# A change to a kernel

A Trainium2 kernel in raw Bass. Each change is traced through the code before it is run; then its result is given, and at the end why.

## The inputs

From the reference program:

~~~python
D_MODEL = 2048
BATCH = 1
SEQ = 256
DEPTH = 1
D_INNER_A = 3 * D_MODEL // 2
HEAD_DIM_A = 64
N_HEADS_A = D_INNER_A // HEAD_DIM_A
N_GROUPS_A = 8
HEADS_PER_GROUP = N_HEADS_A // N_GROUPS_A
D_STATE_A = 128
CONV_A = 4
CHUNK = 256
CONV_DIM_A = D_INNER_A + 2 * N_GROUPS_A * D_STATE_A
D_S5 = D_MODEL // 2
S5_GROUP = 16
N_GROUPS_S5 = D_S5 // S5_GROUP
S5_STATE = 64
D_FF = 256 * ((8 * D_MODEL // 3 + 255) // 256)
CONV_FFN = 3
EPS = 1e-6
DT_MIN = 1e-3
DT_MAX = 1e-1
EIG_MAX = -1e-4
IN_COLS = D_INNER_A + CONV_DIM_A + N_HEADS_A + D_S5 + 2 * D_MODEL
kernel_name = "hybrid_ssd_s5_gated_convffn"
~~~

The reference program's inputs, by name, type and shape:

~~~text
x: float32 [1, 256, 2048]
norm_mix_w: float32 [1, 2048]
w_in: float32 [1, 2048, 13360]
conv_a_w: float32 [1, 4, 5120]
conv_a_b: float32 [1, 5120]
dt_bias: float32 [1, 48]
a_log: float32 [1, 48]
d_a: float32 [1, 48]
norm_a_w: float32 [1, 3072]
w_proj_a: float32 [1, 3072, 2048]
s5_lam_re: float32 [1, 64, 64]
s5_lam_im: float32 [1, 64, 64]
s5_log_dt: float32 [1, 64]
s5_b_re: float32 [1, 64, 64, 16]
s5_b_im: float32 [1, 64, 64, 16]
s5_c_re: float32 [1, 64, 16, 64]
s5_c_im: float32 [1, 64, 16, 64]
s5_d: float32 [1, 1024]
w_s5_glu: float32 [1, 1024, 4096]
w_out: float32 [1, 2048, 2048]
norm_ffn_w: float32 [1, 2048]
w_up: float32 [1, 2048, 11264]
conv_ffn_w: float32 [1, 3, 11264]
conv_ffn_b: float32 [1, 11264]
w_down: float32 [1, 5632, 2048]
norm_final_w: float32 [2048]
~~~

## The kernel

This version passes the check below. Parts that the changes do not touch are left out, as marked.

~~~python
import math
from contextlib import ExitStack
import numpy as np
import concourse.bass as bass
from concourse import mybir
F32, F32R, I32 = mybir.dt.float32, mybir.dt.float32r, mybir.dt.int32
ALU, ACTF = mybir.AluOpType, mybir.ActivationFunctionType
ds = bass.ds
P = 128
L = 256
D_MODEL, D_INNER, D_S5, D_FF = 2048, 3072, 1024, 5632
HEADS, GROUPS = 48, 8
# ... lines 13 to 17 left out
KT = D_MODEL // P
S5T = 32
RING = 4
UNIT = 4 * 256
ML = L + P
# ... lines 23 to 34 stand in the diff
_at = 0
for _n, _w in (("norm_mix", 16), ("norm_ffn", 16), ("norm_final", 16), ("norm_a", 24), ("d_a", 24),
               ("conv_a_w", 160), ("conv_a_b", 40), ("conv_f_w", 264), ("conv_f_b", 88), ("s5_d", 8)):
    PARM[_n] = _at
    _at += _w
# ... lines 40 to 47 stand in the diff
class Tally:
    def __init__(self, eng, sem):
        self.eng, self.sem, self.n, self.i, self.per, self.start = eng, sem, 0, None, 0, 0
    def enter(self, i, per, first=0):
        self.i, self.per, self.first, self.start = i, per, first, self.n
    def leave(self, turns):
        assert self.n - self.start == self.per, f"{self.n - self.start} steps in a turn, not {self.per}"
        self.i, self.n = None, self.start + (turns - self.first) * self.per
    def begun(self, ins):
        ins.then_inc(self.sem, 1)
        self.n += 1
    def hold(self, but=0):
        n = self.n - but
        self.eng.wait_ge(self.sem, n if self.i is None else self.i * self.per + (n - self.first * self.per))
# ... lines 62 to 64 left out
def build_program(nc, a, out):
    ctx = ExitStack()
    with ctx:
        base = nc.sbuf_base + -nc.sbuf_base % 64
        room = nc.sbuf_usable_end - base
        K = 1024
        def at(name, shape, dt, off):
            size = 4 * math.prod(shape[1:])
            assert off + size <= room, (name, off, size, room)
            return nc.alloc_sbuf_tensor_at(name, shape, dt, offset=base + off)
        raw = at("raw", [P, RING, UNIT], F32, 0)
        whi = at("whi", [P, RING, UNIT], F32R, 16 * K)
        wlo = at("wlo", [P, RING, UNIT], F32R, 32 * K)
        act16 = at("act16", [P, KT, 2 * L], F32R, 48 * K)
# ... lines 79 to 82 left out
        ff = at("ff", [P, 60, 2 * L], F32R, 48 * K)
# ... lines 84 to 116 left out
        mask = at("mask", [P, ML], F32, W + 16896)
        mask_in = at("mask_in", [P, ML], F32, W + 18432)
        ident = at("ident", [P, P], F32, W + 19968)
        dtt = at("dtt", [P, 2, HEADS], F32, W + 20480)
        dtx, dte, dtd = (at(n, [P, P], F32, 126 * K + k * 512) for k, n in enumerate(("dtx", "dte", "dtd")))
# ... lines 122 to 127 stand in the diff
        hw = at("hw", [P, 2, L], F32, 189 * K)
        hsum = at("hsum", [P, 2, L], F32, C)
        fsum = at("fsum", [P, 2, 2, L], F32, C)
        tsum = at("tsum", [P, 2, L], F32, C + 2048)
        bst = at("bst", [P, L], F32, C + 2048)
# ... lines 133 to 135 left out
        sq = at("sq", [P, 2, L], F32, 185 * K)
# ... lines 137 to 139 left out
        ones = at("ones", [P, P], F32, C + 9856)
# ... lines 141 to 151 left out
        SUM_T, ROOT_T = psum[:, 4:6, 0:1], psum[:, 6, 0:L]
# ... lines 153 to 155 left out
        def sem(name):
            return ctx.enter_context(nc.semaphore(name))
        x_in, w_in = [[sem(f"{n}{k}") for k in range(4)] for n in ("x_in", "w_in")]
        parm_in, s5_in, h_in, out_done, scr_w = map(sem, ("parm_in", "s5_in", "h_in", "out_done", "scr_w"))
        dec_in = [sem("dec_in0"), sem("dec_in1")]
        hi_ready, lo_ready, unit_used, hsum_ready, sum_ready = map(
# ... lines 162 to 166 left out
        xsq_ready, sq_ready, sqacc_ready, ns_ready, rs_ready, v_ready, vhi_ready, vlo_ready = map(
# ... lines 168 to 170 left out
        wdt_in, wdt_ready, dts_ready, dt_half, dt_sum, dt_scaled = map(
            sem, ("wdt_in", "wdt_ready", "dts_ready", "dt_half", "dt_sum", "dt_scaled"))
        s5_square, s5_inv, s5p_ready, u_ready, iota_ready, angm_ready = map(
            sem, ("s5_square", "s5_inv", "s5p_ready", "u_ready", "iota_ready", "angm_ready"))
        ubs_ready, ncz_ready, bu_used, modulus_ready = map(
            sem, ("ubs_ready", "ncz_ready", "bu_used", "modulus_ready"))
        th_ready, sincos, bu_ready, ang_ready, tab_ready, x5_ready, y5_ready, cz_ready, y5_out, y5_gelu, y5_hi, y5_lo = map(
            sem, ("th_ready", "sincos", "bu_ready", "ang_ready", "tab_ready", "x5_ready", "y5_ready", "cz_ready",
                  "y5_out", "y5_gelu", "y5_hi", "y5_lo"))
        tap_ready = sem("tap_ready")
        z_done, conv_done, xbc_done, staged, cb_ready, xp_ready, scan_ready, exp_ready, m_ready, y_ready = map(
            sem, ("z_done", "conv_done", "xbc_done", "staged", "cb_ready", "xp_ready", "scan_ready", "exp_ready",
                  "m_ready", "y_ready"))
        half_hi, half_lo = sem("half_hi"), sem("half_lo")
        ns_free, late_sum, late_h = map(sem, ("ns_free", "late_sum", "late_h"))
        ident_ready, sum_t_ready, root_ready, inv_ready, row_ready = map(
            sem, ("ident_ready", "sum_t_ready", "root_ready", "inv_ready", "row_ready"))
        ysum_ready, yz_ready, ysq_ready, yns_ready, yrs_ready, yv_ready, yhi_ready, ylo_ready = map(
            sem, ("ysum_ready", "yz_ready", "ysq_ready", "yns_ready", "yrs_ready", "yv_ready", "yhi_ready", "ylo_ready"))
        ga_sig, gb_sig, glu_sig, m_sum, m_hi, m_lo, conv2_done, silu2_done, f_sum, f_hi, f_lo = map(
            sem, ("ga_sig", "gb_sig", "glu_sig", "m_sum", "m_hi", "m_lo", "conv2_done", "silu2_done", "f_sum",
# ... lines 192 to 204 stand in the diff
            return psum[:, b:b + 2, :]
        def merged(t, c):
            at_c = t % 2 * L
            return gates[:, t // 2 + 4 * c, :, at_c:at_c + L]
        @block.sync
        def _(sp):
            def up_write(c):
                sp.wait_ge(up_free, c + 1)
                for q in range(4):
                    sp.dma_start(blocks_at[:, :, q, :].rearrange("j p x -> p j x"),
                                 flat[32 * q:32 * q + 32, :, :, :, :].rearrange("p j s t b -> p j (s t b)")
                                 ).then_inc(up_written, 16)
            def up_fetch(c):
                sp.wait_ge(up_written, c * 64 + 64)
                sp.dma_start(quad[:, :, :, :, :].rearrange("p q s t b -> p (q s t b)"),
                             blocks_at.rearrange("j p q x -> (j p) (q x)")).then_inc(up_read, 16)
            for c in range(4):
                sp.dma_start(xin[:, 4 * c:4 * c + 4, :], a["x"][:, 4 * c:4 * c + 4, :]).then_inc(x_in[c], 16)
                sp.dma_start(raw[:, c, :], a["w_u"][c]).then_inc(w_in[c], 16)
# ... lines 224 to 231 left out
            for name in list(PHASES)[1:]:
                groups, quads, per = PHASES[name]
# ... lines 234 to 236 left out
                if name == "up":
                    w = a["w_up"].rearrange("(c g q) p (h n) -> c q h p g n", g=2, q=quads, h=2)
                    def up_units(i):
                        for j in range(4 * quads):
                            n, c, q, half = UNIT0[name] + j, j // (2 * quads), j % (2 * quads) // 2, j % 2
                            sp.wait_ge(lo_ready, i * (4 * quads) + (n - RING + 1))
                            sp.dma_start(raw[:, n % RING, :].rearrange("p (g n) -> p g n", g=2),
                                         w[ds(i * 2 + c, 1), q, half].rearrange("o p g n -> (o p) g n")
                                         ).then_inc(w_in[n % RING], 16)
# ... lines 246 to 254 left out
                    continue
                if name in TOKEN_MAJOR:
                    w = a["w_" + name].rearrange("(c g q) p (h n) -> c q h p g n", g=2, q=quads, h=2)
                    for j in range(groups * quads):
                        n, c, q, half = UNIT0[name] + j, j // (2 * quads), j % (2 * quads) // 2, j % 2
                        sp.wait_ge(lo_ready, n - RING + 1)
# ... lines 261 to 277 stand in the diff
                        n = UNIT0[name] + j
                        sp.wait_ge(lo_ready, i * (per * quads) + (n - RING + 1))
                        at_j = 4 + j if name == "u" else j
                        sp.dma_start(raw[:, n % RING, :],
                                     a["w_" + name][ds(i * (per * quads) + at_j, 1), :, :]
                                     .rearrange("o p n -> (o p) n")).then_inc(w_in[n % RING], 16)
                        if name == "u" and 2 <= j < 10:
                            if j == 2:
                                sp.wait_ge(const_ready, 3)
                            r, g = (j - 2) // 2, j % 2
                            row = 32 * r + 16 * g
                            sp.dma_start(bz[row:row + 16, :, 64 * g:64 * g + 64],
                                         a["s5_b"][2 * r + g]).then_inc(b0_in, 16)
            for c, (k0, k1) in list(enumerate(PIECES))[::2]:
                sp.wait_ge(v_ready, 4 + c + 1)
                sp.dma_start(out[:, k0:k1, :], vn[:, k0:k1, :]).then_inc(out_done, 16)
            sp.wait_ge(out_done, 16 * len(PIECES))
        @block.gpsimd
        def _(pool):
# ... lines 297 to 301 left out
            def load_b(blk):
                for r in range(4):
                    for g in range(2):
                        row = 32 * r + 16 * g
# ... lines 306 to 332 left out
            def mul(to, x, y, op=ALU.mult):
                step.done(G.tensor_tensor(to, x, y, op))
# ... lines 335 to 479 left out
        def _(act):
            step = Tally(act, act_step)
            fn = nc.scalar.activation
            def split_hi(n, ahead=0):
                s = n % RING
                act.wait_ge(w_in[s], ahead * (16 // RING) + 16 * (n // RING + 1))
                if n >= RING:
                    act.wait_ge(unit_used, ahead + (n - RING + 1))
                fn(whi[:, s, :], raw[:, s, :], ACTF.Copy).then_inc(hi_ready, 1)
            def take_hsum(g, end, gi=0, ui=0):
                act.wait_ge(unit_used, ui + end)
                if g:
                    act.wait_ge(sum_ready, gi + g)
                fn(hsum[:, :, :], sums(g, 1), ACTF.Copy).then_inc(hsum_ready, 1)
# ... lines 494 to 497 left out
            def phase(name):
                groups, quads, per = PHASES[name]
# ... lines 500 to 522 left out
            def group_hsum(name, i, r):
                _, per, quads, u0, g0 = phase(name)
# ... lines 525 to 562 left out
            def group_tap(name, i, r):
                _, per, quads, u0, g0 = phase(name)
# ... lines 565 to 576 left out
            def group_silu(name, i, r):
                _, per, quads, u0, g0 = phase(name)
# ... lines 579 to 601 left out
            def mixer_turn(name, i, blk, prev):
                _, per, quads, u0, g0 = phase(name)
                start = prev[0] == "u"
                for r in range(per):
# ... lines 606 to 608 left out
                    last = name == "bc" and i == 1 and r == per - 1
# ... lines 610 to 642 left out
            def gate_turn(i, prev, last=False):
                u0 = UNIT0["gate"] + i * 8
# ... lines 645 to 692 left out
            def proj_turn(c):
                u0 = UNIT0["proj"] + c * 12
# ... lines 695 to 719 left out
            def merged_hi(c):
                act.wait_ge(m_turned, c + 1)
                fn(act16[:, 2 * c:2 * c + 2, 0:L], MT[c % 2].rearrange("p (k n) -> p k n", k=2), ACTF.Copy
                   ).then_inc(m_hi, 1)
            def glu_turn(c):
                u0 = UNIT0["glu"] + c * 4
# ... lines 726 to 728 left out
                for j in range(4):
                    split_hi(u0 + j + RING)
                    if c and j == 2:
                        merged_hi(c - 1)
                glu_sigmoid(c)
            for c in range(8):
                glu_turn(c)
            def weighed_h_hi(g):
# ... lines 737 to 770 stand in the diff
                    act.wait_ge(up_written, c * 64)
                for t in range(2):
                    ins = fn(flat[:, :, :, t, :].rearrange("p j s b -> p s j b"),
                             chunk_banks("up", cc)[:, t, :].rearrange("p (s j b) -> p s j b", s=4, j=4), ACTF.Copy)
                ins.then_inc(up_free, 1)
# ... lines 776 to 778 left out
            def ff_hi(c, skip):
                act.wait_ge(f_sum, c + 1)
                fn(ff[:, ds(c * 2 + skip, 2), 0:L], fsum[:, :, 0, :], ACTF.Copy).then_inc(f_hi, 1)
            def up_step(j, moved=None, cc=0, gated=None, skip=0):
                if moved is not None and j == 1:
                    take_blocks(moved, cc)
                if gated is not None and j == 4:
                    ff_silu(gated)
                if gated is not None and j == 6:
                    ff_hi(gated, skip)
            def up_turn(i, cc, *steps):
                u0 = UNIT0["up"] + cc * 8
# ... lines 791 to 797 stand in the diff
            up_turn(0, 1, 0, 0)
            def up_pair(i, skip):
                up_turn(i, 0, i * 2 - 1, 1, i * 2 - 2, skip)
                up_turn(i, 1, i * 2, 0, i * 2 - 1, skip)
            up_pair(1, 0)
            with act.Fori(2, 5) as i:
                up_pair(i, 0)
            up_pair(5, KT)
            with act.Fori(6, N_UP // 2) as i:
                up_pair(i, KT)
            def up_end(j):
                if j < 8:
# ... lines 810 to 833 stand in the diff
                act.wait_ge(v_ready, 4 + c + 1)
                act.dma_start(out[:, k0:k1, :], vn[:, k0:k1, :]).then_inc(out_done, 16)
            act.wait_ge(out_done, 16 * len(PIECES))
        @block.vector
        def _(dve):
            step = Tally(dve, dve_step)
            V = nc.vector
            def split_lo(n, ahead=0):
                s = n % RING
                dve.wait_ge(hi_ready, ahead + (n + 1))
                V.tensor_tensor(wlo[:, s, :], raw[:, s, :], whi[:, s, :], ALU.subtract).then_inc(lo_ready, 1)
            def add_halves(to, g, gi=0):
                dve.wait_ge(hsum_ready, gi + (g + 1))
                V.tensor_tensor(to, sums(g, 0), hsum[:, :, :], ALU.add).then_inc(sum_ready, 1)
# ... lines 848 to 853 left out
            def mul(to, x, y, op=ALU.mult):
                step.done(V.tensor_tensor(to, x, y, op))
# ... lines 856 to 952 left out
            def phase(name):
                groups, quads, per = PHASES[name]
# ... lines 955 to 980 left out
            def conv_pair(to, tile, taps, w, b, ready, tap_done=False, frm=cpad, only=None):
                for k in only or range(taps - (2 if tap_done else 1), -1, -1):
                    off = 3 - (taps - 1) + k
                    for t in range(2):
                        src, q = frm[:, t, off:off + L], tile + t
# ... lines 986 to 999 left out
            def group_sums(name, i, r):
                _, per, quads, u0, g0 = phase(name)
# ... lines 1002 to 1007 left out
            def group_conv(name, i, r):
                _, per, quads, u0, g0 = phase(name)
# ... lines 1010 to 1028 left out
            def mixer_turn(name, i, blk, prev):
                _, per, quads, u0, g0 = phase(name)
                start = prev[0] == "u"
                for r in range(per):
# ... lines 1033 to 1035 left out
                    last = name == "bc" and i == 1 and r == per - 1
# ... lines 1037 to 1079 left out
            def gate_turn(i, prev, first_scan=False, next_scan=True):
                u0 = UNIT0["gate"] + i * 8
# ... lines 1082 to 1158 left out
            def proj_turn(c):
                u0 = UNIT0["proj"] + c * 12
# ... lines 1161 to 1176 left out
            def merge(c):
                val_gate = chunk_banks("glu", c).rearrange("p t (g v n) -> p t g v n", g=2, v=2)
                dve.wait_ge(glu_sig, c + 1)
                V.tensor_tensor(hsum[:, :, :].rearrange("p t (g n) -> p t g n", g=2), val_gate[:, :, :, 0, :],
                                tsum[:, :, :].rearrange("p t (g n) -> p t g n", g=2), ALU.mult).then_inc(glu_free, 1)
                dve.wait_ge(glu_free, c + 1)
# ... lines 1183 to 1185 left out
                V.tensor_tensor(merged(c, 0), merged(c, 0), hsum[:, :, :], ALU.add).then_inc(m_sum, 1)
            def merged_lo(c):
                dve.wait_ge(m_hi, c + 1)
                to = act16[:, 2 * c:2 * c + 2, :]
                V.tensor_tensor(to[:, :, L:2 * L], MT[c % 2].rearrange("p (k n) -> p k n", k=2), to[:, :, 0:L],
                                ALU.subtract).then_inc(m_lo, 1)
            def glu_turn(c):
                u0 = UNIT0["glu"] + c * 4
                for j in range(4):
                    split_lo(u0 + j + RING)
                    if c and j == 2:
                        merged_lo(c - 1)
                merge(c)
# ... lines 1199 to 1213 stand in the diff
                dve.wait_ge(hwhi_ready, g + 1)
# ... lines 1215 to 1221 stand in the diff
                    V.tensor_tensor(h[:, k, :], sums(g, 1)[:, t, :], h[:, k, :], ALU.add).then_inc(late_h, 1)
                else:
                    mul(h[:, k, :], sums(g, 1)[:, t, :], h[:, k, :], ALU.add)
                    dve.wait_ge(late_sum, 3)
                    for half in (slice(0, P), slice(P, L)):
# ... lines 1227 to 1265 stand in the diff
            def ff_lo(c, skip):
                dve.wait_ge(f_hi, c + 1)
                to = ff[:, ds(c * 2 + skip, 2), :]
                V.tensor_tensor(to[:, :, L:2 * L], fsum[:, :, 0, :], to[:, :, 0:L], ALU.subtract).then_inc(f_lo, 1)
                dve.wait_ge(f_lo, c + 1)
# ... lines 1271 to 1285 left out
            def up_step(j, turned=None, gated=None, skip=0):
# ... lines 1287 to 1292 left out
                if turned is not None and j == 6:
                    up_turned_back(turned)
                if turned is not None and j == 7:
                    up_scaled(turned)
            def up_turn(i, cc, *steps):
                u0 = UNIT0["up"] + cc * 8
# ... lines 1299 to 1304 stand in the diff
            def up_pair(i, skip):
                up_turn(i, 0, i * 2 - 1, i * 2 - 2, skip)
                up_turn(i, 1, i * 2, i * 2 - 1, skip)
            up_pair(1, 0)
            with dve.Fori(2, 5) as i:
# ... lines 1310 to 1313 left out
            with dve.Fori(6, N_UP // 2) as i:
                step.enter(i, 22, 6)
                up_pair(i, KT)
                step.leave(N_UP // 2)
            def up_end(j):
                if j < 8:
# ... lines 1320 to 1347 stand in the diff
            dve.wait_ge(row_ready, 1)
            for k0, k1 in PIECES:
                row = ROOT_T.rearrange("p (o n) -> p o n", o=1).to_broadcast([P, k1 - k0, L])
                V.tensor_tensor(vn[:, k0:k1, :], vn[:, k0:k1, :], row, ALU.mult).then_inc(v_ready, 1)
# ... lines 1352 to 1365 stand in the diff
                        pe.wait_ge(xwlo_ready, row + 1)
                        pe.wait_ge(half_lo if k < 2 else lo_ready, n + 1)
                    x = act[:, row + (KT if name == "down" and row >= KT else 0), :]
                    first, last = q == 0 and k == 0, q == quads - 1 and k == 3
                    tiles = range(2)
                    def cols(t):
                        return slice(k * L + t * P, k * L + t * P + P)
                    for t in tiles:
                        mm(psum[:, b + t, :], whi[:, s, cols(t)], x, start=first, stop=False)
                    for t in tiles:
                        ins = mm(psum[:, b + t, L:2 * L], wlo[:, s, cols(t)], x[:, 0:L], start=False, stop=last)
                ins.then_inc(unit_used, 1)
            def unit_tokens(name, c, j, act, i=0):
                n = UNIT0[name] + c * (2 * PHASES[name][1]) + j
                pe.wait_ge(lo_ready, i * 16 + (n + 1))
                if j == 0 and name == "up":
                    if isinstance(i, int):
# ... lines 1383 to 1388 stand in the diff
                        pe.wait_ge(sum_ready, GROUP0["gate"] - 1 + at_c)
                    for before, free in (("gate", gate_free), ("proj", proj_free), ("glu", glu_free)):
                        if CHUNK0[before] <= at_c - 2 < CHUNK0[before] + PHASES[before][0] // 2:
                            pe.wait_ge(free, at_c - 2 - CHUNK0[before] + 1)
                banks = chunk_banks(name, c)
# ... lines 1394 to 1401 stand in the diff
                ins.then_inc(unit_used, 1)
            def turn_merged(c):
                pe.wait_ge(identm_ready, 1)
                pe.wait_ge(m_sum, c + 1)
                if c >= 2:
                    pe.wait_ge(m_lo, c - 1)
                for k in range(2):
                    for t in range(2):
                        ins = nc.tensor.transpose(MT[c % 2][:, k * L + t * P:k * L + t * P + P],
                                                  merged(c, 0)[:, t, k * P:k * P + P], ident_m[:, :])
                ins.then_inc(m_turned, 1)
# ... lines 1413 to 1533 left out
            pe.wait_ge(y5_lo, 1)
            for c in range(8):
                for j in range(4):
                    unit_tokens("glu", c, j, yb_hl)
                    if c and j == 2:
# ... lines 1539 to 1545 stand in the diff
                    if t == 0:
                        pe.wait_ge(lo_ready, n + 1)
                    for k in range(4):
                        x, w = ff[:, 4 * q + k + KT, :], slice(k * L + t * P, k * L + t * P + P)
                        end = q == quads - 1 and k == 3
# ... lines 1551 to 1556 left out
                if t == 1:
                    for q in (quads - 2, quads - 1):
                        s = (UNIT0["down"] + (2 * per - 1) * quads + q) % RING
                        for k in range(4):
                            x, w = ff[:, 4 * q + k + KT, 0:L], slice(k * L + P, k * L + 2 * P)
# ... lines 1562 to 1604 stand in the diff
            for t in range(2):
                mm(SUM_T[:, t, :], sqacc[:, 0, t * P:t * P + P], ones[:, 0:1], start=True, stop=False)
            for t in range(2):
                pe.wait_ge(sq_ready, 17 + t)
                ins = mm(SUM_T[:, t, :], sq[:, 1, t * P:t * P + P], ones[:, 0:1], start=False, stop=True)
# ... lines 1610 to 1629 left out
def kernel(**inputs):
# ... lines 1631 to 1633 left out
    w_in = v["w_in"][0]
# ... lines 1635 to 1669 left out
~~~

## The check

Each version is built for the chip and then run in the instruction-level simulator with its race detector on. The run must end, and the outputs must be finite and agree with the reference within bounds. A version can fail by a data race, a semaphore race, a deadlock, NaN or inf, wrong values, a read of memory that it has not written, or a refusal by the build. The simulator fills memory that was never written with NaN and refuses most reads of bytes that still belong to an earlier tile.

## Change 1, to the kernel above

~~~diff
--- before.py
+++ after.py
@@ -23,12 +23,16 @@
 PHASES = {"u0": (1, 4, 1), "u": (3, 4, 3), "zx": (24, 4, 4), "bc": (8, 4, 4), "gate": (16, 4, 2),
           "proj": (8, 6, 2), "glu": (16, 2, 2), "out": (8, 4, 2), "up": (44, 4, 2), "down": (8, 11, 4)}
 TOKEN_MAJOR = ("gate", "proj", "glu", "up")
+MIXED = ("out", "down")
 UNIT0, GROUP0, CHUNK0, N_UNITS, N_ALL, N_CHUNKS = {}, {}, {}, 0, 0, 0
 for _n, (_g, _q, _b) in PHASES.items():
     UNIT0[_n], GROUP0[_n], CHUNK0[_n] = N_UNITS, N_ALL, N_CHUNKS
     N_UNITS += _g * _q
     if _n in TOKEN_MAJOR:
         N_CHUNKS += _g // 2
+    elif _n in MIXED:
+        N_CHUNKS += 3
+        N_ALL += 2
     else:
         N_ALL += _g
 PARM = {}
@@ -40,8 +44,6 @@
 N_PARM = _at
 PIECES = [(0, 1), (1, 2)] + [(k, k + 2) for k in range(2, KT, 2)]
 N_UP = PHASES["up"][0] // 2
-DOWN_ORDER = [(0, q) for q in range(10)] + [(1, q) for q in range(9)] + [(0, 10), (1, 9), (1, 10)]
-DOWN_ORDER += [(r, q) for r in (2, 3) for q in range(11)]
 LOG2E, LN2_HI, LN2_LO = 1.4426950408889634, 0.693359375, -2.12194440054690583e-4
 MAGIC = 12582912.0
 TWO_PI = 6.2831850
@@ -122,6 +124,10 @@
         dtw = at("dtw", [P, 3, P], F32, 152 * K)
         ncz = at("ncz", [P, 4, 32], F32, W + 20864)
         quad = at("quad", [P, 4, 4, 2, 32], F32, 185 * K - 64)
+        quad_out = at("quad_out", [P, 4, 2, 4, 32], F32, 112 * K)
+        turned_out = at("turned_out", [P, 4, L], F32, 116 * K)
+        quad_down = at("quad_down", [P, 4, 2, 4, 32], F32, 96 * K)
+        turned_down = at("turned_down", [P, 4, L], F32, 100 * K)
         flat = at("flat", [P, 4, 4, 2, 32], F32, 189 * K - 64)
         cpad4 = at("cpad4", [P, 4, L + 4], F32, 193 * K - 64)
         C = W + 21 * K
@@ -192,13 +198,17 @@
                   "f_hi", "f_lo"))
         up_free, up_turned, cpad4_ready = map(sem, ("up_free", "up_turned", "cpad4_ready"))
         up_written, up_read = map(sem, ("up_written", "up_read"))
+        out_free, out_turned, out_added, down_free, down_turned, down_added = map(
+            sem, ("out_free", "out_turned", "out_added", "down_free", "down_turned", "down_added"))
         gate_free, proj_free, glu_free, m_turned, identm_ready = map(
             sem, ("gate_free", "proj_free", "glu_free", "m_turned", "identm_ready"))
         block = ctx.enter_context(nc.Block())
         def col(name, n):
             return parm[:, ds(n + PARM[name], 1)]
+        def group_bank(g):
+            return 2 * ((g + (GROUP0["out"] <= g < GROUP0["down"])) % 2)
         def sums(g, half):
-            b = 2 * (g % 2)
+            b = group_bank(g)
             return psum[:, b:b + 2, half * L:half * L + L]
         def chunk_banks(name, c):
             b = 2 * ((CHUNK0[name] + c) % 2)
@@ -261,17 +271,20 @@
                         sp.dma_start(raw[:, n % RING, :].rearrange("p (g n) -> p g n", g=2), w[c, q, half]
                                      ).then_inc(w_in[n % RING], 16)
                     continue
-                if name == "down":
-                    for i in range(2):
-                        for j, (r, q) in enumerate(DOWN_ORDER):
-                            n = UNIT0[name] + 44 * i + j
-                            sp.wait_ge(lo_ready, n - RING + 1)
-                            sp.dma_start(raw[:, n % RING, :], a["w_down"][44 * i + r * 11 + q]
+                if name in MIXED:
+                    w = a["w_" + name].rearrange("(c g q) p (h n) -> c q h p g n", g=2, q=quads, h=2)
+                    for j in range(groups * quads):
+                        n, c, q, half = UNIT0[name] + j, j // (2 * quads), j % (2 * quads) // 2, j % 2
+                        sp.wait_ge(lo_ready, n - RING + 1)
+                        if c < 3:
+                            sp.dma_start(raw[:, n % RING, :].rearrange("p (g n) -> p g n", g=2), w[c, q, half]
                                          ).then_inc(w_in[n % RING], 16)
-                            if i == 0 and j in (2, 10):
-                                up_write(N_UP - 2 + j // 8)
-                            if i == 0 and j in (3, 11):
-                                up_fetch(N_UP - 2 + j // 8)
+                        else:
+                            sp.dma_start(raw[:, n % RING, :], a["w_" + name][j]).then_inc(w_in[n % RING], 16)
+                        if name == "down" and j in (2, 10):
+                            up_write(N_UP - 2 + j // 8)
+                        if name == "down" and j in (3, 11):
+                            up_fetch(N_UP - 2 + j // 8)
                     continue
                 with sp.Fori(0, groups // per) as i:
                     for j in range(per * quads):
@@ -737,34 +750,44 @@
                 act.wait_ge(hw_ready, g + 1)
                 act.nop(nofuse=True)
                 fn(nw[:, ds(g * 2, 2), 0:L], hw[:, :, :], ACTF.Copy).then_inc(hwhi_ready, 1)
-            def residual_phase(name, n, i, r, prev=None, last=False):
-                groups, quads, per = PHASES[name]
-                u0, g0 = UNIT0[name], GROUP0[name]
-                for j in range(quads):
-                    if not (last and r == per - 1 and j >= quads - RING):
-                        split_hi(u0 + r * quads + j + RING, i * (per * quads))
-                    if prev is not None and j == 1:
-                        weighed_h_hi(prev)
-                    if name == "out" and isinstance(i, int) and r == 0 and j == 1:
-                        merged_hi(7)
-                if last and r == per - 1:
-                    act.wait_ge(sqacc_ready, 17)
-                    for n, (t, at_t) in enumerate(((0, slice(0, L)), (1, slice(0, P)), (1, slice(P, L)))):
-                        act.wait_ge(late_h, n + 1)
-                        fn(sq[:, t, at_t], h[:, KT - 2 + t, at_t], ACTF.Square).then_inc(sq_ready, 1)
-                        if t == 0:
-                            fn(tsum[:, 0, 0:1], ones[:, 0:1], ACTF.Sqrt)
-                    return
-                take_hsum(g0 + r, u0 + (r + 1) * quads, i * per, i * (per * quads))
-                act.wait_ge(sum_ready, i * per + (g0 + r + 1))
-                act.wait_ge(sqacc_ready, i * per + (9 * n + r + 1))
-                fn(sq[:, :, :], h[:, ds(i * (2 * per) + 2 * r, 2), :], ACTF.Square).then_inc(sq_ready, 1)
-            residual_phase("out", 0, 0, 0)
-            residual_phase("out", 0, 0, 1, 0)
-            with act.Fori(1, 4) as i:
-                residual_phase("out", 0, i, 0, i * 2 - 1)
-                residual_phase("out", 0, i, 1, i * 2)
-            weighed_h_hi(7)
+            QUADRANTS = [(q, j) for q in range(4) for j in range(4)]
+            def quadrants(to, name, c, first, last, free):
+                if first == 0:
+                    act.wait_ge(unit_used, UNIT0[name] + (c + 1) * (2 * PHASES[name][1]))
+                sums_at = chunk_banks(name, c).rearrange("p t (s j b) -> p t s j b", s=4, j=4)
+                for q, j in QUADRANTS[first:last]:
+                    ins = fn(to[32 * j:32 * j + 32, :, :, q, :].rearrange("p s t b -> p t s b"),
+                             sums_at[32 * q:32 * q + 32, :, :, j, :], ACTF.Copy)
+                if last == 16:
+                    ins.then_inc(free, 1)
+            def squares_of(pair, nth):
+                act.wait_ge(sqacc_ready, nth)
+                fn(sq[:, :, :], h[:, 2 * pair:2 * pair + 2, :], ACTF.Square).then_inc(sq_ready, 1)
+            def out_tail(s):
+                his = {15: 0, 17: 1, 23: 2, 25: 3, 31: 4, 33: 5, 35: 6, 36: 7}
+                if s in his:
+                    weighed_h_hi(his[s])
+                after = {15: (0, 1), 21: (1, 2), 23: (2, 3), 29: (3, 4), 30: (6, 5), 31: (4, 6), 33: (5, 7), 34: (7, 8)}
+                if s in after:
+                    pair, nth = after[s]
+                    if pair < 6:
+                        act.wait_ge(out_added, pair // 2 + 1)
+                    else:
+                        act.wait_ge(sum_ready, GROUP0["out"] + (pair - 5))
+                    squares_of(pair, nth)
+            for s in range(32):
+                split_hi(UNIT0["out"] + s + RING)
+                if s == 1:
+                    merged_hi(7)
+                c, j = s // 8 - 1, s % 8
+                if c >= 0 and j < 5:
+                    parts = (0, 3, 6, 9, 12, 16)
+                    if c and j == 0:
+                        act.wait_ge(out_turned, c)
+                    quadrants(quad_out, "out", c, parts[j], parts[j + 1], out_free)
+                out_tail(s)
+                if s in (27, 31):
+                    take_hsum(GROUP0["out"] + s // 4 - 6, UNIT0["out"] + s + 1)
             def take_blocks(c, cc):
                 act.wait_ge(unit_used, c * 8 + (UNIT0["up"] + 8))
                 if not (isinstance(c, int) and c == 0):
@@ -791,7 +814,9 @@
                 for j in range(8):
                     split_hi(u0 + j + RING, i * 16)
                     up_step(j, *steps)
-                    if isinstance(i, int) and i == 0 and cc == 0 and j == 5:
+                    if isinstance(i, int) and i == 0 and cc == 0:
+                        out_tail(32 + j)
+                    if isinstance(i, int) and i == 0 and cc == 1 and j == 0:
                         act.wait_ge(ns_ready, 2)
                         root(D_MODEL, rs_ready, GROUPS + 2)
             up_turn(0, 0)
@@ -810,24 +835,30 @@
                     up_step(j, N_UP - 1, 1, N_UP - 2, KT)
                 else:
                     up_step(j - 8, None, 0, N_UP - 1, KT)
-            def residual(i, r, end):
-                g0, u0 = GROUP0["down"], UNIT0["down"]
-                take_hsum(g0 + r, u0 + end, i * 4, i * 44)
-                act.wait_ge(sum_ready, i * 4 + (g0 + r + 1))
-                act.wait_ge(sqacc_ready, i * 4 + (9 + r + 1))
-                fn(sq[:, :, :], h[:, ds(i * 8 + 2 * r, 2), :], ACTF.Square).then_inc(sq_ready, 1)
-            def down_start(i):
-                for j in range(22):
-                    split_hi(UNIT0["down"] + j + RING, i * 44)
-                    if i == 0 and j < 16:
-                        up_end(j)
-                    if j == 19:
-                        residual(i, 0, 20)
-                residual(i, 1, 22)
-            for i in range(2):
-                down_start(i)
-                for r in (2, 3):
-                    residual_phase("down", 1, i, r, last=i == 1)
+            for s in range(88):
+                if s < 88 - RING:
+                    split_hi(UNIT0["down"] + s + RING)
+                if s < 16:
+                    up_end(s)
+                c, j = s // 22 - 1, s % 22
+                if c >= 0 and j < 7:
+                    parts = (0, 3, 6, 8, 10, 12, 14, 16)
+                    if c and j == 0:
+                        act.wait_ge(down_turned, c)
+                    quadrants(quad_down, "down", c, parts[j], parts[j + 1], down_free)
+                if c >= 0 and j in (9, 10):
+                    act.wait_ge(down_added, c + 1)
+                    squares_of(2 * c + j - 9, 9 + 2 * c + j - 8)
+                if s == 76:
+                    take_hsum(GROUP0["down"], UNIT0["down"] + 77)
+                    act.wait_ge(sum_ready, GROUP0["down"] + 1)
+                    squares_of(6, 16)
+            act.wait_ge(sqacc_ready, 17)
+            for n, (t, at_t) in enumerate(((0, slice(0, L)), (1, slice(0, P)), (1, slice(P, L)))):
+                act.wait_ge(late_h, n + 1)
+                fn(sq[:, t, at_t], h[:, KT - 2 + t, at_t], ACTF.Square).then_inc(sq_ready, 1)
+                if t == 0:
+                    fn(tsum[:, 0, 0:1], ones[:, 0:1], ACTF.Sqrt)
             act.wait_ge(sum_t_ready, 1)
             fn(rcol[:, :, :], SUM_T, ACTF.Sqrt, bias=EPS, scale=1.0 / D_MODEL).then_inc(root_ready, 1)
             for c, (k0, k1) in list(enumerate(PIECES))[1::2]:
@@ -1199,15 +1230,21 @@
             for c in range(8):
                 glu_turn(c)
             def weigh_h(g):
-                if not (isinstance(g, int) and g == 0):
+                if g:
                     dve.wait_ge(hwlo_ready, g)
-                dve.wait_ge(sum_ready, g + (GROUP0["out"] + 1))
+                if g < 6:
+                    dve.wait_ge(out_added, g // 2 + 1)
+                else:
+                    dve.wait_ge(sum_ready, GROUP0["out"] + (g - 5))
                 for t in range(2):
                     ins = V.tensor_scalar(hw[:, t, :], h[:, ds(g * 2 + t, 1), :].rearrange("p o n -> p (o n)"),
                                           col("norm_ffn", g * 2 + t), None, ALU.mult)
                 ins.then_inc(hw_ready, 1)
             def weigh_out(g):
-                dve.wait_ge(sum_ready, g + (GROUP0["down"] + 1))
+                if g < 6:
+                    dve.wait_ge(down_added, g // 2 + 1)
+                else:
+                    dve.wait_ge(sum_ready, GROUP0["down"] + (g - 5))
                 for k in (2 * g, 2 * g + 1):
                     step.begun(V.tensor_scalar(vn[:, k, :], h[:, k, :], col("norm_final", k), None, ALU.mult))
             def weighed_h_lo(g):
@@ -1215,7 +1252,7 @@
                 to = nw[:, ds(g * 2, 2), :]
                 V.tensor_tensor(to[:, :, L:2 * L], hw[:, :, :], to[:, :, 0:L], ALU.subtract).then_inc(hwlo_ready, 1)
             def late_adds(t):
-                g, k = GROUP0["down"] + 7, KT - 2 + t
+                g, k = GROUP0["down"] + 1, KT - 2 + t
                 dve.wait_ge(late_sum, t + 1)
                 mul(h[:, k, :], sums(g, 0)[:, t, :], h[:, k, :], ALU.add)
                 if t == 0:
@@ -1227,39 +1264,42 @@
                         V.tensor_tensor(h[:, k, half], LAST[:, half], h[:, k, half], ALU.add).then_inc(late_h, 1)
                 dve.wait_ge(late_h, 2 * t + 1)
                 step.begun(V.tensor_scalar(vn[:, k, :], h[:, k, :], col("norm_final", k), None, ALU.mult))
-            def residual_phase(name, i, r, prev=None, last=False):
-                groups, quads, per = PHASES[name]
-                u0, g0 = UNIT0[name], GROUP0[name]
-                for j in range(quads):
-                    if not (last and r == per - 1 and j >= quads - RING):
-                        split_lo(u0 + r * quads + j + RING, i * (per * quads))
-                    if prev is not None and j == 0:
-                        if name == "out":
-                            weigh_h(prev)
-                        else:
-                            weigh_out(prev)
-                    if prev is not None and j == 2 and name == "out":
-                        weighed_h_lo(prev)
-                    if name == "out" and isinstance(i, int) and r == 0 and j == 0:
-                        merged_lo(7)
-                if last and r == per - 1:
-                    for t in range(2):
-                        late_adds(t)
-                    return
-                hg = h[:, ds(i * (2 * per) + 2 * r, 2), :]
+            def turn_chunk(c, quad, to, free, turned, added):
+                dve.wait_ge(free, c + 1)
+                if c:
+                    dve.wait_ge(added, c)
+                V.transpose(to[:, :, :], quad[:, :, :, :, :].rearrange("p s t q b -> p s (t q b)")
+                            ).then_inc(turned, 1)
+            def add_chunk(c, to, turned, added):
+                hg = h[:, 4 * c:4 * c + 4, :]
                 dve.wait_ge(h_in, 16)
-                dve.wait_ge(hsum_ready, i * per + (g0 + r + 1))
+                dve.wait_ge(turned, c + 1)
+                V.tensor_tensor(hg, to[:, :, :], hg, ALU.add).then_inc(added, 1)
+            def residual(name, r):
+                g = GROUP0[name] + (r - 6)
+                hg = h[:, 2 * r:2 * r + 2, :]
+                dve.wait_ge(hsum_ready, g + 1)
                 mul(hg, hg, hsum[:, :, :], ALU.add)
-                V.tensor_tensor(hg, sums(g0 + r, 0), hg, ALU.add).then_inc(sum_ready, 1)
-            residual_phase("out", 0, 0)
-            residual_phase("out", 0, 1, 0)
-            with dve.Fori(1, 4) as i:
-                step.enter(i, 2, 1)
-                residual_phase("out", i, 0, i * 2 - 1)
-                residual_phase("out", i, 1, i * 2)
-                step.leave(4)
-            weigh_h(7)
-            weighed_h_lo(7)
+                V.tensor_tensor(hg, sums(g, 0), hg, ALU.add).then_inc(sum_ready, 1)
+            def out_tail(s):
+                los = {16: 0, 18: 1, 24: 2, 26: 3, 32: 4, 34: 5, 35: 6, 36: 7}
+                if s in los:
+                    weighed_h_lo(los[s])
+                weighed = {14: 0, 16: 1, 22: 2, 24: 3, 30: 4, 32: 5, 34: 6, 35: 7}
+                if s in weighed:
+                    weigh_h(weighed[s])
+            for s in range(32):
+                split_lo(UNIT0["out"] + s + RING)
+                if s == 0:
+                    merged_lo(7)
+                c, j = s // 8 - 1, s % 8
+                if c >= 0 and j == 5:
+                    turn_chunk(c, quad_out, turned_out, out_free, out_turned, out_added)
+                if c >= 0 and j == 6:
+                    add_chunk(c, turned_out, out_turned, out_added)
+                out_tail(s)
+                if s in (27, 31):
+                    residual("out", s // 4)
             def ff_product(c):
                 dve.wait_ge(silu2_done, c + 1)
                 V.tensor_tensor(fsum[:, :, 0, :], fsum[:, :, 0, :], fsum[:, :, 1, :], ALU.mult).then_inc(f_sum, 1)
@@ -1299,6 +1339,8 @@
                 for j in range(8):
                     split_lo(u0 + j + RING, i * 16)
                     up_step(j, *steps)
+                    if isinstance(i, int) and i == 0 and cc == 0:
+                        out_tail(32 + j)
             dve.wait_ge(cpad4_ready, 1)
             up_turn(0, 0)
             up_turn(0, 1, 0)
@@ -1320,28 +1362,24 @@
                     up_step(j, N_UP - 1, N_UP - 2, KT)
                 else:
                     up_step(j - 8, None, N_UP - 1, KT)
-            def residual(i, r):
-                g = GROUP0["down"] + r
-                hg = h[:, ds(i * 8 + 2 * r, 2), :]
-                dve.wait_ge(hsum_ready, i * 4 + (g + 1))
-                mul(hg, hg, hsum[:, :, :], ALU.add)
-                V.tensor_tensor(hg, sums(g, 0), hg, ALU.add).then_inc(sum_ready, 1)
-            def down_start(i):
-                for j in range(22):
-                    split_lo(UNIT0["down"] + j + RING, i * 44)
-                    if i and j == 0:
-                        weigh_out(3)
-                    if i == 0 and j < 16:
-                        up_end(j)
-                    if j == 19:
-                        residual(i, 0)
-                    if j == 20:
-                        weigh_out(i * 4)
-                residual(i, 1)
-            for i in range(2):
-                down_start(i)
-                for r in (2, 3):
-                    residual_phase("down", i, r, prev=i * 4 + r - 1, last=i == 1)
+            for s in range(88):
+                if s < 88 - RING:
+                    split_lo(UNIT0["down"] + s + RING)
+                if s < 16:
+                    up_end(s)
+                c, j = s // 22 - 1, s % 22
+                if c >= 0 and j == 7:
+                    turn_chunk(c, quad_down, turned_down, down_free, down_turned, down_added)
+                    add_chunk(c, turned_down, down_turned, down_added)
+                if c >= 0 and j == 8:
+                    weigh_out(2 * c)
+                    weigh_out(2 * c + 1)
+                if s == 76:
+                    residual("down", 6)
+                if s == 77:
+                    weigh_out(6)
+            late_adds(0)
+            late_adds(1)
             dve.wait_ge(root_ready, 1)
             V.reciprocal(rcol[:, :, :], rcol[:, :, :]).then_inc(inv_ready, 1)
             step.hold()
@@ -1352,14 +1390,16 @@
         @block.tensor
         def _(pe):
             mm = nc.tensor.matmul
-            def unit(name, r, q, act, i=0, at_j=None):
+            def unit(name, r, q, act, i=0):
                 groups, quads, per = PHASES[name]
-                n, g = UNIT0[name] + (r * quads + q if at_j is None else at_j), GROUP0[name] + r
+                n, g = UNIT0[name] + r * quads + q, GROUP0[name] + (r - 6 if name in MIXED else r)
                 if name != "u0":
                     pe.wait_ge(lo_ready, i * (per * quads) + (n + 1))
-                if q == 0 and g + (i * per if isinstance(i, int) else 0) >= 2:
+                if q == 0 and name in MIXED:
+                    pe.wait_ge(out_free if name == "out" else down_free, r - 4)
+                elif q == 0 and g + (i * per if isinstance(i, int) else 0) >= 2:
                     pe.wait_ge(sum_ready, i * per + (g - 1))
-                s, b = n % RING, 2 * (g % 2)
+                s, b = n % RING, group_bank(g)
                 for k in range(4):
                     row = 4 * q + k
                     if name == "u0":
@@ -1383,6 +1423,13 @@
                         pe.wait_ge(sum_ready, GROUP0["down"] - 1 + c)
                     else:
                         pe.wait_ge(up_free, i * 2 + (c - 1))
+                elif j == 0 and name == "down":
+                    if c < 2:
+                        pe.wait_ge(up_free, N_UP - 1 + c)
+                    else:
+                        pe.wait_ge(down_free, c - 1)
+                elif j == 0 and name == "out" and c == 2:
+                    pe.wait_ge(out_free, 1)
                 elif j == 0:
                     at_c = CHUNK0[name] + c
                     if at_c < 2:
@@ -1394,8 +1441,10 @@
                 last = j == 2 * PHASES[name][1] - 1
                 high, low = (w[:, n % RING, :].rearrange("p (g k n) -> p k g n", g=2, k=2) for w in (whi, wlo))
                 for k in range(2):
+                    row = 2 * j + k
+                    row += KT if name == "down" and row >= KT else 0
                     for t in range(2):
-                        x_hi, x_lo = (act[:, 2 * j + k, off + t * P:off + t * P + P] for off in (0, L))
+                        x_hi, x_lo = (act[:, row, off + t * P:off + t * P + P] for off in (0, L))
                         mm(banks[:, t, :], x_hi, high[:, k], start=j == 0 and k == 0, stop=False)
                         mm(banks[:, t, :], x_hi, low[:, k], start=False, stop=False)
                         ins = mm(banks[:, t, :], x_lo, high[:, k], start=False, stop=last and k == 1)
@@ -1539,7 +1588,7 @@
                         turn_merged(c - 1)
             def late_tile(t):
                 _, quads, per = PHASES["down"]
-                b = 2 * ((GROUP0["down"] + 2 * per - 1) % 2) + t
+                b = group_bank(GROUP0["down"] + 1) + t
                 for q in (quads - 2, quads - 1):
                     n = UNIT0["down"] + (2 * per - 1) * quads + q
                     s = n % RING
@@ -1562,43 +1611,36 @@
                             ins = mm(LAST, whi[:, s, w], x, start=q == quads - 2 and k == 0,
                                      stop=q == quads - 1 and k == 3)
                     ins.then_inc(late_sum, 1)
-            def plain_turn(name, i, src, ready=None, need=None):
-                groups, quads, per = PHASES[name]
-                for r in range(per):
-                    for q in range(quads):
-                        if ready is not None and r == 0:
-                            pe.wait_ge(ready, need(q))
-                        if ready is not None and q == 0:
-                            pe.wait_ge(glu_free, 7 + r)
-                        unit(name, r, q, src, i)
-                        if ready is not None and r == 0 and q == 1:
-                            turn_merged(7)
-            def down_turn(i):
-                for j, (r, q) in enumerate(DOWN_ORDER):
-                    if i == 1 and r == 3 and q >= 9:
-                        continue
-                    if i == 0 and q == 0 and r < 2:
-                        pe.wait_ge(up_free, N_UP - 1 + r)
-                    if i == 0 and r == 0:
-                        pe.wait_ge(f_lo, 2 * q + 2)
-                    unit("down", r, q, ff, i, j)
-            plain_turn("out", 0, act16, m_lo, lambda q: 2 * q + 2)
-            with pe.Fori(1, 4) as i:
-                plain_turn("out", i, act16)
+            for c in range(3):
+                for j in range(8):
+                    if c == 0:
+                        pe.wait_ge(m_lo, j + 1)
+                    unit_tokens("out", c, j, act16)
+                    if c == 0 and j == 1:
+                        turn_merged(7)
+            for r in (6, 7):
+                for q in range(4):
+                    unit("out", r, q, act16)
             for c in range(2):
                 for j in range(8):
                     if c == 0:
                         pe.wait_ge(hwlo_ready, j + 1)
                     unit_tokens("up", c, j, nw)
-                    if c == 0 and j == 4:
+                    if c == 0 and j == 7:
                         pe.wait_ge(sqacc_ready, 9)
                         ones_sum([sqacc[:, k, :] for k in range(2)]).then_inc(ns_ready, 1)
             with pe.Fori(1, N_UP // 2) as i:
                 for c in range(2):
                     for j in range(8):
                         unit_tokens("up", c, j, nw, i)
-            down_turn(0)
-            down_turn(1)
+            for c in range(3):
+                for j in range(22):
+                    if c == 0:
+                        pe.wait_ge(f_lo, j + 1)
+                    unit_tokens("down", c, j, ff)
+            for r in (6, 7):
+                for q in range(11 if r == 6 else 9):
+                    unit("down", r, q, ff)
             late_tile(0)
             late_tile(1)
             pe.wait_ge(sqacc_ready, 19)
~~~

### Trace

1. The hunks in order.
   - Tables: `MIXED = ("out", "down")` gives each of these phases 3 chunks and 2 groups.
   - `DOWN_ORDER` goes.
   - SBUF: `quad_out` at 112 K, `turned_out` at 116 K, `quad_down` at 96 K and `turned_down` at 100 K, 4 KiB each.
   - Six semaphores, from `out_free` to `down_added`; `group_bank` chooses the PSUM pair.
   - sync: MIXED weight loads, chunked for c < 3 and plain after.
   - ACT: `quadrants`, `squares_of` and `out_tail`, a 32-step out loop, the root wait moved to the second up turn, and an 88-step down loop.
   - DVE: `turn_chunk`, `add_chunk`, `residual` and re-indexed `weigh_h`/`weigh_out`.
   - PE: `unit` waits on `out_free`/`down_free`; `unit_tokens` serves out and down; `late_tile` uses `group_bank`; new unit order.

2. Tables. Groups: u0 0, u 1, zx 4, bc 28, out 36, down 38, end 40. Chunks: gate 0, proj 8, glu 12, out 20, up 23, down 45. Units of out: 3·8 + 2·4 = 32 = 8·4; of down: 3·22 + 22 = 88 = 8·11. The unit counts still match `_g * _q`.

3. Do banks collide between chunks and groups? Out chunks 20, 21, 22 use pairs 0, 2, 0. Group 36 gives 2·(37 % 2) = 2, and group 37 gives 0. Up chunks 23 and 24 use 2 and 0. Down chunks 45, 46, 47 use 2, 0, 2; groups 38 and 39 use 0 and 2. Each reuse has a wait: out c=0 and c=1 wait `glu_free` 7 and 8, c=2 waits `out_free` 1, r=6 waits `out_free` 2, r=7 waits `out_free` 3. Up c=0,1 wait `sum_ready` 37, 38. Down c=0,1 wait `up_free` 21, 22, c=2 waits `down_free` 1, r=6 and 7 wait 2 and 3. The thresholds name the right earlier users.

4. Weights. For c < 3 the load puts (g, k, n) in `raw`, and `unit_tokens` reads "p (g k n) -> p k g n" with row 2j+k. With j = 2q + half, that row is 4q + 2·half + k, as packed. For down, rows from 16 up gain KT; j=21 gives 58 and 59, inside the 60 rows of `ff`. From j=24 (out) and j=66 (down) the plain units are r=6, q=0. Consistent.

5. Data turn. `quadrants` sends token block q, feature block j to partitions 32j, slot q. The 32×32 block transposes, which the Trainium skill states for the Vector engine, then leave feature 32j+b on partitions and token 128t+32q+x along the row. `turned_out` adds to `h[:, 4c:4c+4, :]`. The layout agrees. `quad_down` and `turned_down` lie in `ff` rows 24 to 27, inside the skipped rows 16 to 31. Who else holds 112 K to 120 K during out stands in left-out lines.

6. `sq` (185 K) shares bytes with `quad`. The first `up_fetch` follows `up_free` 1, from `take_blocks(0)` at ACT step j=1 of the second up turn. ACT waits `ns_ready` 2 at j=0 of that turn, and PE gives it after `sqacc_ready` 9. So the squares are consumed first. `hw` and `flat` also overlap, and PE chunk 0 waits `hwlo_ready` 8 before its last unit, which `take_blocks(0)` awaits.

7. Out loop, first trips. ACT step s begins with `split_hi(UNIT0["out"] + s + RING)`, which waits `unit_used >= n - RING + 1` = out + s + 1: unit s of out must be finished, since `unit_used` rises once a unit. At s=1 ACT calls `merged_hi(7)`; PE does `turn_merged(7)` after unit 1, and DVE `merged_lo(7)` at s=0 follows; PE unit 7 waits `m_lo` 8. Units 2 to 6 need only earlier values. That start runs.

8. Middle trip. Chunk 0 is copied at ACT s=8 to 12; `out_free` 1 comes at s=12. PE unit 16 (c=2, j=0) wants it, and ACT wants unit 16 only at s=16. DVE turns at s=13, adds at s=14 and weighs; ACT s=15 takes `hw_ready` 1 and `out_added` 1. Chunk 1: `out_free` 2 at s=20; PE unit 24 (r=6, q=0) waits `r - 4` = 2, and ACT wants unit 24 at s=24. Slack of four steps each time.

9. Last trip: does chunk 2 keep that slack for r=7? Chunk 2 has c = s//8 − 1 = 2, so s=24 to 28. `parts = (0, 3, 6, 9, 12, 16)` ends with j=4, hence s=28, and only there does `if last == 16: ins.then_inc(free, 1)` raise `out_free` to 3. PE unit 28 is r=7, q=0, and runs `pe.wait_ge(out_free, 3)` before its matmuls. ACT step s=28 first issues `split_hi(out + 32)`, waiting `unit_used >= out + 29`, which is unit 28 finished.

10. Could another instruction supply either count? `out_free` is incremented only in `quadrants` with last 16: at s=12, 20 and 28. `unit_used` reaches out + 28 with units 0 to 27; the 29th is unit 28 itself. The last quadrant copies stand after the `split_hi` on ACT, and the Trainium skill states ScalarE's queue is strict FIFO, so they cannot pass the wait. PE's program places unit 28 before any up unit, and its MATMULs keep program order. ACT waits for PE unit 28; PE unit 28 waits for ACT step 28. The cycle holds on every schedule.

11. The `take_hsum` at s=27 does not break it: it needs `unit_used` out + 28 and `sum_ready` 36, both met, and DVE's residual for r=6 follows. DVE then stops at s=28 for `hi_ready`.

12. Does down repeat this? Chunk 2 is copied at s=66 to 72, and r=7 starts at unit 77; `down_free` 3 comes five steps ahead. The cycle is in out only, where a group has 4 units and copying takes five steps.

13. Weighing. Banks, weight layout, row mapping and buffer sharing close where printed. The `out_free` 3 against `unit_used` out + 29 cycle is certain and comes before up, down or any output. Forecast: the run stops with ACT in step 28 of out and PE at unit 28.

Verdict before the run: it deadlocks (chance of passing: 3 in 100).

### Result

The version deadlocked.

~~~text
DeadlockException: Deadlock detected!
simulate(): machine quiescent with 48 timeline(s) still parked — deadlock:
  core 0 I-11554: parked on SemWait { wait: SyncWait { sync_type: semaphore, id: 220, ant_name: Some("out_free"), wait_mode: sem_ge_imm, wait_value: Some(3), wait_reg: None }, receive_overhead_ns: 29 }
  core 0 I-11572
~~~

## Trying a fix

Step 9 found this fault. The parked wait on `out_free` for 3 is PE unit 28's; the count comes from ACT at s=28, behind a `split_hi` needing unit 28. The message is cut after I-11572. Chunk copies must end by j=3; down already has slack.

~~~diff
--- before.py
+++ after.py
@@ -781,6 +781,6 @@
                     merged_hi(7)
                 c, j = s // 8 - 1, s % 8
-                if c >= 0 and j < 5:
-                    parts = (0, 3, 6, 9, 12, 16)
+                if c >= 0 and j < 4:
+                    parts = (0, 4, 8, 12, 16)
                     if c and j == 0:
                         act.wait_ge(out_turned, c)
~~~

The sixteen copies now end at s=11, 19 and 27. Step 27 needs only units up to 27, so `out_free` reaches 3 before ACT asks for unit 28. `out_turned` waits stay at j=0 and DVE still turns at j=5, so both are met. The remaining risk is a second fault behind this one: the SBUF owners of 112 K to 120 K, the left-out square sums, or the down phase, none yet exercised to the end. Chance of passing: 82 in 100.

The patched version passed the check.

The pass confirms that the cycle was the only fault the check finds here; the patched version was not run on a chip. The patch cures it and gives up no part of the change. "Chunk copies must end by j=3" is false for chunks 0 and 1, released at s=12 and 20 for units 16 and 24; only chunk 2 needs it. Placing the chunk 2 copies of s=28 before that step's `split_hi` would also do.

## Why change 1 failed

The rule comes from the code: a semaphore cycle across two in-order streams. Before the change, group r of "out", for r of 2 or more, waited through `g - 1` for the sum of group r - 2, whose copy ACT took right after step 4r - 5, ahead of the `split_hi` that needs unit 4r. No release was spread over later steps. A chip would hang on the same waits (not run).

The trace in hindsight. The forecast before the run was right, by the real cause. Steps 9 and 10 decided it, and both hold. Recounted: the phase start plus 29 in `unit_used`, increments at s=12, 20 and 28, `down_free` 3 at s=72 against unit 77, banks 2 and 0 for the out groups, `ff` rows 24 to 27. Step 5 left the holders of 112 K to 120 K to left-out lines; the patched version keeps those buffers and passes, which settles it for the simulator. Steps 2 to 8 and 12 named no second fault, and the pass shows none.

To carry over. When a bank's release is spread over steps of a loop that also prefetches behind the consumer's progress, compute for each release the step that raises it and the step whose wait needs its consumer finished. Do it for the last, shorter group too: here its second group began four units after the chunk, while the copy took five steps.
